# A change to a kernel

A Trainium2 kernel in Tile. Each change is traced through the code before it is run; then its result is given, and at the end why.

## The inputs

From the reference program:

~~~python
D_MODEL = 1024
BATCH = 1
SEQ = 512
DEPTH = 2
N_MIXERS = 2
NORM_EPS = 1e-6
D_RNN = 128 * round(4 * D_MODEL / (3 * 128))
LRU_BLOCKS = 16
LRU_BLOCK = D_RNN // LRU_BLOCKS
LRU_C = 8.0
CONV_WIDTH = 4
FOX_HEADS = 16
FOX_HEAD_DIM = D_MODEL // FOX_HEADS
QUERY_BLOCK = 128
PEER_HEADS = 8
PEER_KEYS = 128
PEER_EXPERTS = PEER_KEYS * PEER_KEYS
PEER_TOPK = 16
PEER_QDIM = 256
PEER_HALF = PEER_QDIM // 2
TOKEN_CHUNK = 128
kernel_name = 'hybrid_rglru_fox_peer_adaln'
~~~

The reference program's inputs, by name, type and shape:

~~~text
x: float32 [1, 512, 1024]
c: float32 [1, 1024]
l0_mix_norm_g: float32 [1024]
l0_mix_mod_w: float32 [1024, 3072]
l0_mix_mod_b: float32 [3072]
l0_lru_in_w: float32 [1024, 2816]
l0_lru_conv_w: float32 [4, 1408]
l0_lru_conv_b: float32 [1408]
l0_lru_ra_w: float32 [16, 88, 88]
l0_lru_ra_b: float32 [1408]
l0_lru_ri_w: float32 [16, 88, 88]
l0_lru_ri_b: float32 [1408]
l0_lru_lambda: float32 [1408]
l0_lru_out_w: float32 [1408, 1024]
l0_ffn_norm_g: float32 [1024]
l0_ffn_mod_w: float32 [1024, 3072]
l0_ffn_mod_b: float32 [3072]
l0_peer_q_w: float32 [1024, 2048]
l0_peer_subkey1: float32 [8, 128, 128]
l0_peer_subkey2: float32 [8, 128, 128]
l0_peer_u: float32 [16384, 1024]
l0_peer_v: float32 [16384, 1024]
l1_mix_norm_g: float32 [1024]
l1_mix_mod_w: float32 [1024, 3072]
l1_mix_mod_b: float32 [3072]
l1_fox_in_w: float32 [1024, 4112]
l1_fox_f_b: float32 [16]
l1_fox_q_norm_g: float32 [64]
l1_fox_k_norm_g: float32 [64]
l1_fox_out_w: float32 [1024, 1024]
l1_ffn_norm_g: float32 [1024]
l1_ffn_mod_w: float32 [1024, 3072]
l1_ffn_mod_b: float32 [3072]
l1_peer_q_w: float32 [1024, 2048]
l1_peer_subkey1: float32 [8, 128, 128]
l1_peer_subkey2: float32 [8, 128, 128]
l1_peer_u: float32 [16384, 1024]
l1_peer_v: float32 [16384, 1024]
~~~

## The kernel

This version passes the check below. Parts that the changes do not touch are left out, as marked.

~~~python
import itertools
import concourse.bass as bass
import concourse.tile as tile
from concourse import mybir
F32 = mybir.dt.float32
F32R = mybir.dt.float32r
BF = mybir.dt.bfloat16
F16 = mybir.dt.float16
I32 = mybir.dt.int32
U32 = mybir.dt.uint32
AF = mybir.ActivationFunctionType
OP = mybir.AluOpType
AX = mybir.AxisListType
PSUM = bass.MemoryType.PSUM
S = 512
# ... lines 16 to 31 left out
NEG = -3.0e38
# ... lines 33 to 61 left out
def setup(tc, ctx, g, x, c, out):
# ... lines 63 to 70 left out
    g.work = ctx.enter_context(pool(tc, name="work", bufs=2))
# ... lines 72 to 78 left out
    ji = offsets(g, g.work)
# ... lines 80 to 88 left out
def offsets(g, pool):
    ji = pool.tile([128, 128], I32, name="ji", tag="ji", bufs=1)
    g.nc.gpsimd.iota(ji, pattern=[[1, 128]], base=0, channel_multiplier=-1)
    return ji
# ... lines 93 to 98 left out
def x_loads(g, queue):
    g.xguard = pool(g.tc, name="xp", bufs=1, side="right")
    xp = g.xguard.__enter__()
    g.X = []
    g.xnext = g.outs.pop(0)
    for t in range(TC):
        xt = xp.tile([128, D], F32, name=f"x{t}")
        queue.dma_start(xt, g.xdram[t * 128:(t + 1) * 128, :])
        g.X.append(xt)
        yield
def store_x(g, t, half=None):
    ds = slice(0, D) if half is None else slice(half * 512, half * 512 + 512)
    g.tc.keep_in_program_order(g.nc.scalar.dma_start(g.xnext[t * 128:(t + 1) * 128, ds], g.X[t][:, ds]))
# ... lines 112 to 133 left out
        raw, bufs = self.g.wraw, 2
# ... lines 135 to 172 left out
def mod_gen(g, pool, mwT, sub, rows, bufs=2, pin=True, queue=None, ring=None, unit=1.2):
# ... lines 174 to 181 left out
    for k, r in enumerate(rows):
        wf = got.pop(0)
        dot = g.small.tile([128, 1], F32, name="mdot", tag="mdot")
        i = nc.vector.scalar_tensor_tensor(wf, wf, 1.0, g.sc, op0=OP.mult, op1=OP.mult, accum_out=dot)
        if pin:
            g.tc.keep_in_program_order(i)
        if KD <= r < 2 * KD:
            nc.vector.tensor_scalar(dot, dot, sub.b[:, r:r + 1], 1.0, op0=OP.add, op1=OP.add)
# ... lines 190 to 195 left out
def mod_pool(g, pool, mwT, sub, rows, bufs):
    nc = g.nc
    V, A, P = nc.vector, nc.scalar, nc.gpsimd
    pin = g.tc.keep_in_program_order
    if any(KD <= r < 2 * KD for r in rows):
        bg = pool.tile([128, KD], F32, name="mbg", tag="mbg", bufs=1)
        V.scalar_tensor_tensor(bg, sub.b[:, KD:2 * KD], 1.0, sub.g, op0=OP.add, op1=OP.mult)
    def summed(r, wf):
        dot = pool.tile([128, 1], F32, name="qdot", tag="qdot", bufs=4)
        pin(A.activation(wf, wf, AF.Copy, accum_out=dot))
        if KD <= r < 2 * KD:
            A.activation(sub.cols[r], dot, AF.Identity, scale=sub.g[:, r - KD:r - KD + 1], bias=bg[:, r - KD:r - KD + 1])
        else:
            A.activation(sub.cols[r], dot, AF.Identity, bias=sub.b[:, r:r + 1])
# ... lines 210 to 249 left out
def norm_first(g, mwT, sub):
    tc, nc = g.tc, g.nc
    V, A, T = nc.vector, nc.scalar, nc.tensor
# ... lines 253 to 257 left out
    with pool(tc, name="mw0", bufs=10) as mw, pool(tc, name="nw", bufs=2) as nw, \
# ... lines 259 to 282 left out
        V.scalar_tensor_tensor(bg, sub.b[:, KD:2 * KD], 1.0, sub.g, op0=OP.add, op1=OP.mult)
# ... lines 284 to 289 left out
        def dot(r):
            wf = rows.pop(r).rearrange("p a b -> p (a b)")
            d = nw.tile([128, 1], F32, name="dot", tag="dot", bufs=4)
            pin(V.scalar_tensor_tensor(wf, wf, 1.0, g.sc, op0=OP.mult, op1=OP.mult, accum_out=d))
            def column():
                if r < KD:
                    pin(A.activation(cols[r], d, AF.Identity, bias=sub.b[:, r:r + 1]))
                else:
                    k = r - KD
                    pin(A.activation(cols[r], d, AF.Identity, scale=sub.g[:, k:k + 1], bias=bg[:, k:k + 1]))
# ... lines 300 to 323 left out
        def finish(k):
            hk = nw.tile([128, S], F32, name="hk", tag="hk")
            pin(A.activation(hk, xt[k], AF.Identity, scale=cols[KD + k], bias=cols[k]))
# ... lines 327 to 350 left out
def normed_rows(g, nw, t, bufs=3):
    nc = g.nc
    V, A = nc.vector, nc.scalar
    X = g.X[t]
# ... lines 355 to 357 left out
    for i in range(2):
        A.activation(xn[:, half[i]], X[:, half[i]], AF.Square, scale=D ** -0.5, accum_out=ss[:, i:i + 1])
    ms = nw.tile([128, 1], F32, name="ms", tag="ms")
    V.tensor_scalar(ms, ss[:, 0:1], ss[:, 1:2], EPS, op0=OP.add, op1=OP.add)
    rs = nw.tile([128, 1], F32, name="rs", tag="rs")
    g.tc.keep_in_program_order(nc.gpsimd.tensor_tensor(rs, ms, g.mhalf, op=OP.pow))
    for i in range(2):
        V.tensor_scalar(xn[:, half[i]], X[:, half[i]], rs, None, op0=OP.mult)
    return xn
def squares(g, t, i):
# ... lines 368 to 372 left out
    g.tc.keep_in_program_order(g.nc.scalar.activation(xn[:, half], g.X[t][:, half], AF.Square, scale=D ** -0.5,
                                                      accum_out=ss[:, i:i + 1]))
def root(g, t):
    _, ss, ms, rs = g.rown[t]
    pin = g.tc.keep_in_program_order
    pin(g.nc.vector.tensor_scalar(ms, ss[:, 0:1], ss[:, 1:2], EPS, op0=OP.add, op1=OP.add))
    pin(g.nc.gpsimd.tensor_tensor(rs, ms, g.mhalf, op=OP.pow))
def scaled(g, t):
    xn, rs = g.rown[t][0], g.rown[t][3]
    for i in range(2):
        half = slice(i * D // 2, (i + 1) * D // 2)
        g.tc.keep_in_program_order(g.nc.vector.tensor_scalar(xn[:, half], g.X[t][:, half], rs, None, op0=OP.mult))
def norm(g, cols, ffn):
    tc, nc = g.tc, g.nc
    V, A, T = nc.vector, nc.scalar, nc.tensor
# ... lines 388 to 390 left out
    with pool(tc, name="hw", bufs=2) as nw, pool(tc, name="nps1", bufs=1, space=PSUM) as psum:
        if ffn:
            tc.keep_in_program_order(A.activation(g.spare[:, 0:1], g.mhalf, AF.Gelu))
        def finish(k, src, cs, act):
            n = cs.stop - cs.start
            hk = nw.tile([128, n], F32, name="hk", tag=f"hk{n}")
            A.activation(hk.rearrange("p (t c) -> p t c", c=128), src, AF.Identity, scale=cols[KD + k], bias=cols[k])
# ... lines 398 to 463 left out
def add_gated(g, t, cs, ps, grow):
    nc = g.nc
    n = cs.stop - cs.start
    tmp = g.work.tile([128, 512], F32, name="gt", tag="gt")
    pin = g.tc.keep_in_program_order
    pin(nc.vector.tensor_mul(tmp[:, :n], ps, grow[:, cs]))
    return lambda: pin(nc.vector.tensor_add(g.X[t][:, cs], g.X[t][:, cs], tmp[:, :n]))
# ... lines 471 to 526 left out
    def tile(self, *a, **k):
        self.n += 1
        return self.pools[(self.n - 1) % len(self.pools)].tile(*a, **k)
# ... lines 530 to 554 left out
def lru(g, h, head, conv, bias, lam, during, grow_fn, after):
    tc, nc = g.tc, g.nc
    V, A = nc.vector, nc.scalar
    with pool(tc, name="lruy", bufs=1) as ly:
# ... lines 559 to 561 left out
        with pool(tc, name="lru", bufs=1) as lp, pool(tc, name="lruw", bufs=2) as lw:
# ... lines 563 to 565 left out
            nc.sync.dma_start(gb, bias)
# ... lines 567 to 575 left out
            A.activation(th, az, AF.Tanh, scale=0.5)
            V.tensor_scalar(den, th, 3.0, None, op0=OP.add)
            V.reciprocal(den, den)
            V.tensor_scalar(u, th, -1.0, 1.0, op0=OP.mult, op1=OP.add)
# ... lines 580 to 589 left out
            with pool(tc, name="lps2", bufs=2, space=PSUM) as psum2:
# ... lines 591 to 594 left out
                def gates(chunks):
                    sg, T, m = {}, {}, {}
                    for o in chunks:
                        gh, gl = g.stream.take()
                        ins = [i for i in (o - 1, o, o + 1) if 0 <= i < NR]
                        for w in range(2):
# ... lines 601 to 607 left out
                            A.activation(sg[o, w], ps, AF.Tanh, scale=0.5, bias=gb[:, w, o:o + 1])
                    for o in chunks:
                        r = sg[o, 0]
                        T[o] = lw.tile([128, S], F32, name="T", tag="T")
                        A.activation(T[o], r, AF.Tanh, scale=sp2[:, o:o + 1], bias=sp2[:, o:o + 1])
                        A.activation(r, r, AF.Exp, scale=sp4[:, o:o + 1], bias=sp4[:, o:o + 1])
                    for o in chunks:
                        m[o] = lw.tile([128, S], F32, name="m", tag="m")
                        tc.keep_in_program_order(A.activation(m[o], T[o], AF.Sqrt, scale=0.25))
                    for o in chunks:
                        a, i_ = sg[o, 0], sg[o, 1]
                        V.scalar_tensor_tensor(m[o], a, 1.0, m[o], op0=OP.add, op1=OP.mult)
                        V.scalar_tensor_tensor(i_, i_, 1.0, xc[o], op0=OP.add, op1=OP.mult)
                        V.tensor_mul(m[o], m[o], i_)
                        hs = T[o]
                        V.tensor_tensor_scan(hs, a, m[o], 0.0, op0=OP.mult, op1=OP.add)
                        V.tensor_mul(hs, hs, ge[o])
                        split(g, yhi[:, o, :], ylo[:, o, :], hs)
                for j in range(NR):
# ... lines 627 to 631 left out
                    A.activation(xc[j], ps, AF.Identity, scale=cv[:, j, 3:4], bias=cv[:, j, 4:5])
                    for k in (2, 1, 0):
                        V.scalar_tensor_tensor(xc[j], xp[:, k:k + S], cv[:, j, k:k + 1], xc[j],
                                               op0=OP.mult, op1=OP.add)
# ... lines 636 to 661 left out
def atanh2(g, out, u, u2):
    V = g.nc.vector
    V.tensor_mul(u2, u, u)
    n = 8
    V.tensor_scalar(out, u2, 2.0 / (2 * n + 1), 2.0 / (2 * n - 1), op0=OP.mult, op1=OP.add)
    for k in range(n - 2, -1, -1):
        V.tensor_mul(out, out, u2)
        V.tensor_scalar(out, out, 2.0 / (2 * k + 1), None, op0=OP.add)
# ... lines 670 to 697 left out
def peer(g, norm_fn, u, v, grow_fn, query_rows, nq, last_rows, nd, cost):
    tc, nc = g.tc, g.nc
    V, A, T = nc.vector, nc.scalar, nc.tensor
# ... lines 701 to 706 left out
    with pool(tc, name="pk", bufs=1) as pk:
# ... lines 708 to 757 left out
        def search(hd):
# ... lines 759 to 762 left out
            for i in range(8):
                n = ROWN[i]
                V.tensor_tensor(cand[:, :, ROWO[i]:ROWO[i] + n], v2[:, :, 0:n],
                                v1[:, :, i:i + 1].to_broadcast([128, TC, n]), op=OP.add)
            V.tensor_tensor(cand[:, :, ROWO[8]:NCAND], v1[:, :, 8:16],
                            v2[:, :, 0:1].to_broadcast([128, TC, 8]), op=OP.add)
# ... lines 769 to 828 left out
        def fold(x, n, last):
            while n > 2:
                V.tensor_tensor(x[:, 0:n // 2, :], x[:, 0:n:2, :], x[:, 1:n:2, :], op=OP.add)
                n //= 2
            a, b = (x[:, i, :].rearrange("p (h k) -> p h k", h=PH) for i in range(2))
            V.tensor_tensor(last, a, b, op=OP.add)
# ... lines 835 to 875 left out
        def weights():
            ex = env["exp"] = rs.tile([128, TC, PH, TOPK], F32, name="exps")
            V.tensor_tensor(ex, top, top[:, :, :, 0:1].to_broadcast([128, TC, PH, TOPK]), op=OP.subtract)
            A.activation(ex, ex, AF.Exp)
            gs = env["sum"] = rs.tile([128, TC, PH], F32, name="sums")
            V.tensor_reduce(gs, ex, axis=AX.X, op=OP.add)
            V.reciprocal(gs, gs)
        def route(t):
# ... lines 884 to 891 left out
            if t >= nd - 1:
                ei = (pk if t >= nd else rt).tile([128, 128], I32, name="ei", tag="ei" if t >= nd else "back")
                V.scalar_tensor_tensor(ei, e[0], float(PK), e[1], op0=OP.mult, op1=OP.add)
                e.append(ei)
            yield RS * 1.1
        def looked_up(t, pu, pw, psum):
# ... lines 898 to 907 left out
            def fetch(j):
# ... lines 909 to 919 left out
                nc.gpsimd.indirect_dma_start(out=r, out_offset=None, in_=u,
                                             in_offset=bass.IndirectOffsetOnAxis(ap=eix[:, j:j + 1], axis=0))
# ... lines 922 to 930 left out
            for j in range(XT):
# ... lines 932 to 937 left out
                pin(V.scalar_tensor_tensor(r, r, 1.0, hn, op0=OP.mult, op1=OP.mult, accum_out=act[:, j:j + 1]))
# ... lines 939 to 950 left out
            V.tensor_reduce(most[own], back[own], axis=AX.X, op=OP.max, apply_absolute_value=True)
# ... lines 952 to 976 left out
        def dense_gates(t, pu, pw, psum, todo):
# ... lines 978 to 998 left out
            def products(n, p2, pg):
                st = pw.tile([128, 128, 16], F32, name="st", tag="st", bufs=3)
                for q in range(4):
# ... lines 1002 to 1010 left out
                    A.activation(st[:, :, q * 4:q * 4 + 4], gps.rearrange("p t e -> p e t"), AF.Copy, scale=1.0 / GSCALE)
# ... lines 1012 to 1037 left out
        def gathered(t, out):
# ... lines 1039 to 1041 left out
            def fetch(src, j):
                rows = env["gat"].tile([128, D], F32, name="rows", tag="gat")
                i = nc.gpsimd.indirect_dma_start(out=rows, out_offset=None, in_=src,
                                                 in_offset=bass.IndirectOffsetOnAxis(ap=ei[:, j:j + 1], axis=0))
# ... lines 1046 to 1053 left out
            for j in range(128):
                r = ahead.pop(0)
                tc.keep_in_program_order(
                    V.scalar_tensor_tensor(r, r, 1.0, hn, op0=OP.mult, op1=OP.mult, accum_out=act[:, j:j + 1]))
# ... lines 1058 to 1062 left out
            for j in range(128):
# ... lines 1064 to 1069 left out
                else:
                    i = V.scalar_tensor_tensor(acc, r, w, acc, op0=OP.mult, op1=OP.add)
# ... lines 1072 to 1114 left out
        with pool(tc, name="vw", bufs=2) as vw, pool(tc, name="vps", bufs=2, space=PSUM) as psum:
# ... lines 1116 to 1192 left out
            for t in range(TC - 1, -1, -1):
# ... lines 1194 to 1199 left out
                for d in range(2):
# ... lines 1201 to 1204 left out
                    add = add_gated(g, t, ds, acc[t][d] if t < nd else rest[t - nd][0][:, ds], env["grow"])
                    if t:
                        add()
                        if g.outs:
                            squares(g, t, d)
                    else:
                        late.append(add)
                for d, add in enumerate(late):
                    add()
                    if not g.outs:
                        store_x(g, t, d)
                if not g.outs:
                    if t:
                        store_x(g, t)
                elif t:
                    if t < TC - 1:
                        scaled(g, t + 1)
                    root(g, t)
                    if t == 1:
                        g.stream.more(1)
            g.order = range(TC - 1, -1, -1)
def log_sigmoid(g, lp, z, n):
    V, A = g.nc.vector, g.nc.scalar
    a, b, c, d = (lp.tile([n, S], F32, name=f"ls{i}", tag=f"ls{i}") for i in range(4))
    A.activation(a, z, AF.Abs)
    A.activation(a, a, AF.Tanh, scale=0.5)
    V.tensor_scalar(b, a, 3.0, None, op0=OP.add)
    V.reciprocal(b, b)
    V.tensor_scalar(a, a, -1.0, 1.0, op0=OP.mult, op1=OP.add)
    V.tensor_mul(a, a, b)
    atanh2(g, c, a, b)
    V.tensor_scalar(d, z, 0.0, None, op0=OP.min)
    V.tensor_sub(d, d, c)
    return d
def fox_plan(wqk, wv, wf, wog, out_w):
    blk = (KD, 128)
    vp = out_plan(wv, KD)
    plan = vp[:KD // 4] + [(wf, blk, 1)] + vp[KD // 4:] + [(wog[j], blk, 1) for j in range(LATE)]
    plan += [(wqk[j], blk, 2) for j in range(KD)] + [(wog[j], blk, 1) for j in range(LATE, KD)]
    return plan + out_plan(out_w, KD)
def fox(g, norm_fn, fb, qg, kg, during, grow_fn, after):
    tc, nc = g.tc, g.nc
    V, A, T = nc.vector, nc.scalar, nc.tensor
    cx = g.dram.tile([FH, 2, 4, S], F32R, name="cx")
    with pool(tc, name="foxy", bufs=1) as fy:
        y = fy.tile([128, KD, S], F32, name="y")
        eguard = pool(tc, name="eps", bufs=2, space=PSUM)
        eps = eguard.__enter__()
        order = list(g.order)
        with pool(tc, name="fox", bufs=1) as fp:
            steps = norm_fn()
            hhi, hlo = h = next(steps)
            vt = fp.tile([128, TC, D], F32, name="vt")
            def values(half, own, psum, ws, between=None):
                acc = {t: psum.tile([128, 512], F32, name="vacc", tag="vacc", bufs=2) for t in own}
                for i in range(KD // 2):
                    if len(ws) == i:
                        ws.append(g.stream.take(0))
                    whi, wlo = ws[i]
                    if between and i == 2:
                        between()
                    for k in (2 * i, 2 * i + 1):
                        for t in own:
                            ts = slice(t * 128, (t + 1) * 128)
                            T.matmul(acc[t], hhi[:, k, ts], whi[:, k % 2, :], start=(k == 0), stop=False)
                            T.matmul(acc[t], hhi[:, k, ts], wlo[:, k % 2, :], start=False, stop=False)
                            T.matmul(acc[t], hlo[:, k, ts], whi[:, k % 2, :], start=False, stop=(k == KD - 1))
                for t in own:
                    A.activation(vt[:, t, half * 512:half * 512 + 512], acc[t], AF.Copy, scale=0.5)
            ws = []
            values(0, order[:2], eps, ws, lambda: next(steps))
            for _ in steps:
                pass
            qgc = fp.tile([128, 1], F32, name="qgc")
            nc.sync.dma_start(qgc, qg)
            kgc = fp.tile([128, 1], F32, name="kgc")
            nc.sync.dma_start(kgc, kg)
            V.tensor_scalar(qgc, qgc, FE ** -0.5, None, op0=OP.mult)
            fbc = fp.tile([FH, 1], F32, name="fbc")
            nc.sync.dma_start(fbc, fb)
            sel = fp.tile([128, 128 + NU * 4 - 2], F32, name="sel")
            V.memset(sel, 0.0)
            for hd in range(2):
                r = NU * 4 - 2 + hd
                V.memset(sel[hd * 64:hd * 64 + 64, r:r + 1], 1.0)
            def chosen(i, u):
                r = NU * 4 - 2 - u * 4 - i * 2
                return sel[:, r:r + 128]
            selT = fp.tile([128, 2, NU, 128], F32R, name="selT")
            mask = fp.tile([128, 128], F32, name="mask")
            V.tensor_scalar(mask, offsets(g, g.work), 0.5, -1.0e30, op0=OP.is_gt, op1=OP.mult)
            with pool(tc, name="foxf", bufs=1) as ff, \
                    pool(tc, name="fps0", bufs=1, space=PSUM) as psum:
                values(0, order[2:], psum, ws)
                ps = psum.tile([128, S], F32, name="pacc", tag="acc")
                wf, = g.stream.take()
                for k in range(KD):
                    for x in h:
                        T.matmul(ps, wf[:, k, :], x[:, k, :], start=(k == 0 and x is hhi), stop=(k == KD - 1 and x is hlo))
                z = ff.tile([FH, S], F32, name="z")
                A.activation(z, ps[32:32 + FH], AF.Copy)
                V.scalar_tensor_tensor(z, ps[:FH], fbc, z, op0=OP.add, op1=OP.add)
                lf = log_sigmoid(g, ff, z, FH)
                one = ff.tile([FH, S], F32, name="one")
                V.tensor_tensor(one, z, z, op=OP.is_equal)
                cum = ff.tile([FH, S], F32, name="cum")
                V.tensor_tensor_scan(cum, one, lf, 0.0, op0=OP.mult, op1=OP.add)
                oner = ff.tile([FH, S], F32R, name="oner")
                V.tensor_copy(oner, one)
                ch = ff.tile([FH, S], F32R, name="ch")
                cl = ff.tile([FH, S], F32R, name="cl")
                split(g, ch, cl, cum)
                nch = ff.tile([FH, S], F32R, name="nch")
                ncl = ff.tile([FH, S], F32R, name="ncl")
                V.tensor_scalar(nch, ch, -1.0, None, op0=OP.mult)
                V.tensor_scalar(ncl, cl, -1.0, None, op0=OP.mult)
                for side, rows in enumerate(((oner, oner, ch, cl), (nch, ncl, oner, oner))):
                    for i, r in enumerate(rows):
                        tc.keep_in_program_order(nc.gpsimd.dma_start(cx[:, side, i, :], r))
                for i in range(2):
                    for u in range(NU):
                        ps = psum.tile([128, 128], F32, name="selps", tag="selps", bufs=2)
                        T.transpose(ps, chosen(i, u), g.ident)
                        A.activation(selT[:, i, u, :], ps, AF.Copy)
                ws = []
                values(1, order[:2], eps, ws)
                values(1, order[2:], psum, ws)
            eguard.__exit__(None, None, None)
            with pool(tc, name="foxw", bufs=2) as fw, \
                    pool(tc, name="fps", bufs=2, space=PSUM) as psum:
                def heads_norm(parts):
                    n = S // NU
                    ss = psum.tile([128, n], F32, name="ssq", tag="n", bufs=1)
                    raw = []
                    for i, gc in enumerate(parts):
                        ps = proj_t(g, psum, h)
                        sq = fw.tile([128, S], F32, name="sq", tag="sq", bufs=1)
                        A.activation(sq, ps, AF.Square)
                        r = fw.tile([128, S], F32, name="raw", tag=f"raw{i}")
                        A.activation(r, ps, AF.Copy, scale=gc)
                        for u in range(NU):
                            T.matmul(ss, chosen(i, u), sq[:, u * n:(u + 1) * n], start=(i == 0 and u == 0),
                                     stop=(i == 1 and u == NU - 1))
                        raw.append(r)
                    V.tensor_scalar(ss, ss, 1.0 / FE, EPS, op0=OP.mult, op1=OP.add)
                    V.reciprocal(ss, ss)
                    A.activation(ss, ss, AF.Sqrt)
                    rh = fw.tile([128, n], F32R, name="rh", tag="rh", bufs=1)
                    rl = fw.tile([128, n], F32R, name="rl", tag="rl", bufs=1)
                    split(g, rh, rl, ss)
                    out = []
                    for i, r in enumerate(raw):
                        b = psum.tile([128, S], F32, name="rsb", tag="n", bufs=1)
                        for u in range(NU):
                            us = slice(u * n, (u + 1) * n)
                            T.matmul(b[:, us], selT[:, i, u, :], rh, start=True, stop=False)
                            T.matmul(b[:, us], selT[:, i, u, :], rl, start=False, stop=True)
                        V.tensor_mul(r, r, b)
                        out.append(r)
                    return out
                def gate(j):
                    if j < LATE:
                        A.activation(y[:, j, :], proj_t(g, psum, h), AF.Tanh, scale=0.5)
                    else:
                        sg = fw.tile([128, S], F32, name="sg", tag="sq", bufs=1)
                        A.activation(sg, proj_t(g, psum, h), AF.Tanh, scale=0.5)
                        V.scalar_tensor_tensor(y[:, j, :], sg, 1.0, y[:, j, :], op0=OP.add, op1=OP.mult)
                bg = Background(*during(fw))
                for j in range(LATE):
                    gate(j)
                    bg.pump(1.2)
                def prepare(j):
                    qn, kn = heads_norm((qgc, kgc))
                    stacks = []
                    for par in range(2):
                        own = slice(par * 64, par * 64 + 64)
                        oth = slice(64 - par * 64, 128 - par * 64)
                        hd = j * 2 + par
                        qs = fw.tile([128, S], F32R, name="qs", tag="qs", bufs=4)
                        qx = fw.tile([68, S], F32R, name="qx", tag="qx", bufs=4)
                        A.activation(qs[own], qn[own], AF.Copy)
                        V.tensor_sub(qs[oth], qn[own], qs[own])
                        A.activation(qx[0:64], qn[own], AF.Copy)
                        nc.gpsimd.dma_start(qx[64:68], cx[hd, 0])
                        stacks.append([qs, qx])
                    for par in range(2):
                        own = slice(par * 64, par * 64 + 64)
                        oth = slice(64 - par * 64, 128 - par * 64)
                        hd = j * 2 + par
                        ks = fw.tile([128, S], F32R, name="ks", tag="ks", bufs=4)
                        kx = fw.tile([68, S], F32R, name="kx", tag="kx", bufs=4)
                        A.activation(ks[own], kn[own], AF.Copy)
                        A.activation(ks[oth], kn[own], AF.Copy)
                        V.tensor_sub(kx[0:64], kn[own], ks[own])
                        nc.gpsimd.dma_start(kx[64:68], cx[hd, 1])
                        stacks[par] += [ks, kx]
                    return stacks
                def attend(j, stacks):
                    vh = fw.tile([128, TC, 128], F32R, name="vh", tag="vh")
                    vl = fw.tile([128, TC, 128], F32R, name="vl", tag="vl")
                    split(g, vh, vl, vt[:, :, j * 128:(j + 1) * 128])
                    for par in range(2):
                        own = slice(par * 64, par * 64 + 64)
                        qs, qx, ks, kx = stacks[par]
                        pth = fw.tile([128, TC, S], F32R, name="pth", tag="pth", bufs=1)
                        ptl = fw.tile([128, TC, S], F32R, name="ptl", tag="ptl", bufs=1)
                        for qb in range(TC):
                            n = (qb + 1) * 128
                            qsl = slice(qb * 128, n)
# ... lines 1414 to 1422 stand in the diff
                            V.reciprocal(l, l)
                            V.tensor_scalar(p[:, :n], p[:, :n], l, None, op0=OP.mult)
                            tp = psum.tile([128, TC, 128], F32, name="tp", tag="tp")
                            for kb in range(qb + 1):
                                T.transpose(tp[:, kb, :], p[:, kb * 128:kb * 128 + 128], g.ident)
                            split(g, pth[:, :qb + 1, qsl], ptl[:, :qb + 1, qsl], tp[:, :qb + 1, :])
                        o = psum.tile([128, S], F32, name="o", tag="o", bufs=1)
                        for kb in range(TC):
                            qsl = slice(kb * 128, S)
                            T.matmul(o[:, qsl], vh[:, kb, :], pth[:, kb, qsl], start=(kb == 0), stop=False)
                            T.matmul(o[:, qsl], vh[:, kb, :], ptl[:, kb, qsl], start=False, stop=False)
                            T.matmul(o[:, qsl], vl[:, kb, :], pth[:, kb, qsl], start=False, stop=(kb == TC - 1))
                        if j < LATE:
                            V.scalar_tensor_tensor(y[own, j, :], y[own, j, :], 1.0, o[own], op0=OP.add, op1=OP.mult)
                        else:
                            A.activation(y[own, j, :], o[own], AF.Copy)
                        bg.pump(1.2)
                ready = [prepare(0)]
                bg.pump(1.2)
                ready.append(prepare(1))
                for j in range(KD):
                    attend(j, ready[j])
                    if j + 2 < KD:
                        ready.append(prepare(j + 2))
                        bg.pump(1.2)
                    else:
                        bg.finish()
                        if j == KD - 1:
                            grow = grow_fn(psum)
                        n = (KD - LATE) // 2
                        for i in range(LATE + (j + 2 - KD) * n, LATE + (j + 3 - KD) * n):
                            gate(i)
        finish_mixer(g, y, KD, grow, after)
def model(tc, *aps):
    from contextlib import ExitStack
    a = dict(zip(NAMES, aps))
    g = Ctx()
    subs = ("l0_mix", "l0_ffn", "l1_mix", "l1_ffn")
    with ExitStack() as ctx:
        setup(tc, ctx, g, a["x"], a["c"], a["out"])
        mods = {p: Ctx() for p in subs}
        for p, m in mods.items():
            m.g = g.const.tile([128, KD], F32, name="gain_" + p)
            m.b = g.const.tile([128, 3 * KD], F32, name="bias_" + p)
            m.gate = g.const.tile([128, KD], F32, name="gate_" + p)
            m.cols = [g.const.tile([128, 1], F32, name=f"col_{p}{r}") for r in range(2 * KD)]
            m.cols += [m.gate[:, r:r + 1] for r in range(KD)]
        def vectors(*ps):
            for p in ps:
                tc.nc.sync.dma_start(mods[p].b, a[p + "_mb"])
                tc.nc.sync.dma_start(mods[p].g, a[p + "_g"])
        vectors(subs[0])
        first = [r + o for r in range(8) for o in (0, 8)]
        gate = range(16, 24)
        every = (*first, *gate)
        def mod(p, pool, rows=(*first, *gate), bufs=2, queue=tc.nc.gpsimd, ring=None):
            return mod_gen(g, pool, a[p + "_mw"], mods[p], rows, bufs, bufs < 8, queue, ring, 1.45 if ring else 1.2)
        def queried(p, pool, rows):
            return mod_pool(g, pool, a[p + "_mw"], mods[p], list(rows), QROWS)
        def grow(p):
            return lambda psum: row_of(g, psum, mods[p].gate, "grow")
        def normed(p):
            return lambda: norm(g, mods[p].cols, p.endswith("ffn"))
        def arg(p, *names):
            return [a[p + n] for n in names]
        g.stream = Stream(g, lru_plan(*arg("lru_", "in", "gates", "out"))
                          + peer_plan(*arg("l0_", "qw", "sk", "uT", "vp"))
                          + fox_plan(*arg("fox_", "qk", "v", "f", "og", "out"))
                          + peer_plan(*arg("l1_", "qw", "sk", "uT", "vp")))
        def flat(n):
            return a[n].rearrange("c e a b -> (c e) (a b)")
        g.stream.folded = a["fox_f"]
        h, head = norm_first(g, a["l0_mix_mw"], mods["l0_mix"])
        vectors(*subs[1:])
        lru(g, h, head, *arg("lru_", "conv", "bias", "lam"),
            lambda p: (mod("l0_mix", p, gate, MB), mod("l0_ffn", p, first, MB), mod("l1_mix", p, every[:AT], MB)),
            grow("l0_mix"), lambda p: ())
        peer(g, normed("l0_ffn"), flat("l0_u"), flat("l0_v"), grow("l0_ffn"),
             lambda p: (queried("l0_ffn", p, gate), queried("l1_mix", p, every[AT:])), 30 / 15, None, 3, PUMP)
        fox(g, normed("l1_mix"), *arg("fox_", "fb", "qg", "kg"), lambda p: (mod("l1_ffn", p, first[M1:], 1),),
            grow("l1_mix"), lambda p: (later(2.4), mod("l1_ffn", p, first[:M1], 4)))
        peer(g, normed("l1_ffn"), flat("l1_u"), flat("l1_v"), grow("l1_ffn"),
             lambda p: (queried("l1_ffn", p, gate),), 9 / 15, None, 3, PUMP)
        drop_x(g)
def layouts(inp):
# ... lines 1508 to 1524 left out
    def pairs(a, b):
        return C(np.stack([a, b], axis=2))
# ... lines 1527 to 1556 left out
    for l in ("l0", "l1"):
        w = blocks(f[l + "_peer_q_w"])
        o[l + "_qw"] = pairs(w[0::2], w[1::2])
        sk = np.stack([f[l + "_peer_subkey1"], f[l + "_peer_subkey2"]], axis=1)
# ... lines 1561 to 1566 left out
NAMES = ["x", "c",
         *(p + s for p in ("l0_mix", "l0_ffn", "l1_mix", "l1_ffn") for s in ("_mw", "_mb", "_g")),
         *("lru_" + n for n in ("in", "conv", "bias", "gates", "lam", "out")),
# ... lines 1570 to 1584 left out
~~~

## The check

Each version is built for the chip and then run in the instruction-level simulator with its race detector on. The run must end, and the outputs must be finite and agree with the reference within bounds. A version can fail by a data race, a semaphore race, a deadlock, NaN or inf, wrong values, a read of memory that it has not written, or a refusal by the build. The simulator fills memory that was never written with NaN and refuses most reads of bytes that still belong to an earlier tile. Tile gives a tile its slot at its first write; tiles of one tag take their slots in the order in which the code first writes them, while other ready work may be reordered; a deadlock over slots is found when the kernel is built.

## Change 1, to the kernel above

~~~diff
--- before.py
+++ after.py
@@ -1414,9 +1414,8 @@
                             s = psum.tile([128, S], F32, name="s", tag="s")
                             T.matmul(s[:, :n], qs[:, qsl], ks[:, :n], start=True, stop=False)
                             T.matmul(s[:, :n], qx[:, qsl], kx[:, :n], start=False, stop=True)
-                            V.tensor_add(s[:, qsl], s[:, qsl], mask)
                             nm = fw.tile([128, 1], F32, name="nm", tag="nm")
-                            V.tensor_reduce(nm, s[:, :n], axis=AX.X, op=OP.max, negate=True)
+                            V.tensor_tensor_reduce(out=s[:, qsl], in0=s[:, qsl], in1=mask, scale=-1.0, scalar=3e38, op0=OP.add, op1=OP.min, accum_out=nm)
                             p = fw.tile([128, S], F32, name="p", tag="p")
                             l = fw.tile([128, 1], F32, name="l", tag="l")
                             A.activation(p[:, :n], s[:, :n], AF.Exp, bias=nm, accum_out=l)
~~~

### Trace

1. The diff has one hunk, inside `attend`, in the `qb` loop. It removes `V.tensor_add(s[:, qsl], s[:, qsl], mask)`. It keeps the `nm` tile (SBUF, tag `nm`, two slots). It removes `V.tensor_reduce(nm, s[:, :n], ..., op=OP.max, negate=True)`. It adds one `V.tensor_tensor_reduce` that reads `s[:, qsl]` (PSUM) and `mask` (SBUF), writes `s[:, qsl]` in place, and writes `nm` through `accum_out`, with `scale=-1.0`, `scalar=3e38`, `op0=OP.add`, `op1=OP.min`. No tag, pool or shape changes.

2. Operand legality. `s[:, qsl]` is [128, 128] fp32 in PSUM; `mask` is [128, 128] fp32 in SBUF, so one tensor input is in PSUM, and the Trainium skill's PSUM page allows at most one for VectorE. The output is 4-byte in PSUM. `nm` is [128, 1] fp32 in SBUF. All start at partition 0. The limit 3e38 lies below the fp32 maximum of about 3.4e38. Shapes agree at `qb=0` (columns 0:128), `qb=1` (128:256) and `qb=3` (384:512). Whether the builder accepts `min` here is not printed; nothing printed forbids it.

3. Ordering. Does the following ScalarE read still wait? `A.activation(p[:, :n], s[:, :n], AF.Exp, bias=nm, accum_out=l)` reads both outputs, and Tile tracks both tiles. The matmul with `stop=True` precedes as a tracked write of `s`. `nm` is written before its first read and rotates over two slots as before. In-place access is element for element with equal patterns, so no shifted overlap arises. No unordered pair appears.

4. The range of the maximum. The old reduction covered `s[:, :n]`; the new one covers only the diagonal 128 columns. At `qb=0`, n=128, so nothing is lost. At `qb=3`, columns 0:384 are left out. Is that fatal? Softmax is unchanged by any per-row shift, provided no exponential overflows and the sum of the row does not vanish. Every row keeps its own diagonal element unmasked. The added term is `cum[q] - cum[k]`, a sum of log-sigmoids, never positive for k ≤ q, and q and k are normalised per head. An earlier column would have to exceed the diagonal maximum by about 88 to overflow; the gains are not printed, but ordinary ones do not come near. This narrowing is tolerable.

5. The sign. The shift must be minus the maximum. With `mask` equal to 0 or -1.0e30, `s + mask` has maximum M over allowed columns. Scaling by -1 and taking the minimum gives -M, and masked entries become +1e30, which the minimum ignores. So `nm = -M`, the intended bias, when `scale` applies after `op0`.

6. What lands in `out`? The question is whether `out` holds the sum or the scaled sum. The call has one `scale` between `op0` and the reduction, and the natural reading is `out = (in0 op0 in1) * scale`, with `accum_out` reducing that same stream from `scalar`. The Trainium skill does not say. Under that reading, `s[:, qsl]` holds `-(s + mask)`: row 0 of `qb=0` has column 0 equal to -s and columns 1:128 at about +1e30. The Exp still uses default scale 1, with bias -M.

7. Following that row: exp(1e30 - M) is +inf for 127 columns, so `l` is +inf. `V.reciprocal(l, l)` gives 0, and `V.tensor_scalar(p[:, :n], p[:, :n], l, ...)` forms inf * 0, a NaN. The transposes carry it into `tp`, then `split` writes it to `pth`, and the `o` matmuls spread it. Rows 0 to 126 of each block contain masked columns; only row 127 has none, and there the scores are merely negated. At `qb=3` rows 384 to 510 suffer the same.

8. The alternative readings. If `scale` multiplied `in0` before the add, masked entries would be -1e30, the minimum would be near -1e30, every exponential would be 0, `l` would be 0, its reciprocal inf, and 0 * inf NaN again. Only if `scale` touched the reduced stream alone, leaving `out` as `s + mask`, would the Exp see right scores, and the narrowed maximum of step 4 would then be harmless.

9. Weighing. Space, ordering and legality give no fault. The decisive access is the in-place `out=s[:, qsl]` with `scale=-1.0`. Two of three readings give infinity or NaN on every schedule, beginning at the first query block. The forecast is a non-finite value in the attention probabilities; the remaining doubt is whether `out` escapes the scale.

Verdict before the run: it produces NaN or inf (chance of passing: 36 in 100).

### Result

The version produced NaN or inf.

~~~text
NonfiniteError: dt.float32@s_15640_set:[[512, 128], [1, 128]]_acted has 8139 nonfinite elements, 49.676513671875%
~~~

## Trying a fix

Steps 6 and 7 found it. The message's [[512, 128], [1, 128]] is `s[:, :n]` at `qb=0`; 8128 of its 8139 nonfinite elements match the masked triangle, the other 11 likely negated far scores. `out` needs scale 1.0, so `nm` must be negated separately.

~~~diff
--- before.py
+++ after.py
@@ -1416,5 +1416,6 @@
                             T.matmul(s[:, :n], qx[:, qsl], kx[:, :n], start=False, stop=True)
                             nm = fw.tile([128, 1], F32, name="nm", tag="nm")
-                            V.tensor_tensor_reduce(out=s[:, qsl], in0=s[:, qsl], in1=mask, scale=-1.0, scalar=3e38, op0=OP.add, op1=OP.min, accum_out=nm)
+                            V.tensor_tensor_reduce(out=s[:, qsl], in0=s[:, qsl], in1=mask, scale=1.0, scalar=-3e38, op0=OP.add, op1=OP.max, accum_out=nm)
+                            V.tensor_scalar(nm, nm, -1.0, None, op0=OP.mult)
                             p = fw.tile([128, S], F32, name="p", tag="p")
                             l = fw.tile([128, 1], F32, name="l", tag="l")
~~~

With scale 1.0, `s[:, qsl]` holds the masked scores, and the maximum from -3e38, negated in place, gives the Exp its bias. Masked terms become 0 and `l` keeps at least one term of 1. Tile tracks `nm` through both writes, and no slot or space is added. The maximum still omits earlier columns; per-head normalisation and non-positive decay make overflow unlikely. The unprinted gains and the builder's acceptance of `max` here remain small doubts. Chance of passing: 88 in 100.

The patched version produced NaN or inf.

~~~text
NonfiniteError: dt.float32@s_15655_set:[[512, 128], [1, 256]]_acted has 18 nonfinite elements, 0.054931640625%
~~~

### A second try, on top of the first

The first fault is gone: `qb=0` now passes, and the patched part fails at `qb=1`, where [[512, 128], [1, 256]] is `s[:, :n]` with n=256 and 18 of 32768 results are nonfinite. The first patch fell short because it trusted step 4. `nm` still comes from columns 128:256 alone, while the Exp also reads columns 0:128. The likely cause is an earlier allowed score exceeding the diagonal block's maximum by more than about 88, so its exponential overflows; the query and key gains that permit this are not printed. The change set this off by replacing the reduction over `s[:, :n]`. The repair must include the earlier columns in the shift. Reducing only those into `l`, which the Exp overwrites later, keeps the fused diagonal operation and needs no new tile; a wider `mask` would need more space.

~~~diff
--- before.py
+++ after.py
@@ -1417,7 +1417,11 @@
                             nm = fw.tile([128, 1], F32, name="nm", tag="nm")
                             V.tensor_tensor_reduce(out=s[:, qsl], in0=s[:, qsl], in1=mask, scale=1.0, scalar=-3e38, op0=OP.add, op1=OP.max, accum_out=nm)
-                            V.tensor_scalar(nm, nm, -1.0, None, op0=OP.mult)
                             p = fw.tile([128, S], F32, name="p", tag="p")
                             l = fw.tile([128, 1], F32, name="l", tag="l")
+                            if qb:
+                                V.tensor_reduce(l, s[:, :qb * 128], axis=AX.X, op=OP.max, negate=True)
+                                V.scalar_tensor_tensor(nm, nm, -1.0, l, op0=OP.mult, op1=OP.min)
+                            else:
+                                V.tensor_scalar(nm, nm, -1.0, None, op0=OP.mult)
                             A.activation(p[:, :n], s[:, :n], AF.Exp, bias=nm, accum_out=l)
                             V.reciprocal(l, l)
~~~

For `qb` above 0, `l` first holds minus the earlier maximum, and the minimum with the negated diagonal maximum gives minus the maximum over all n columns. No exponent is then above 0, and each row keeps a term of 1. Tile orders the Exp's later write of `l` after that read; the slot is taken slightly earlier but adds no space. The remaining risk is an unexpected meaning of the fused operation's reduction. Chance of passing: 89 in 100.

The patched version passed the check.

The run confirms that the signed scores with a maximum over all n columns pass; the patched version was not run on a chip. The patch cures both faults. It keeps the fused add and reduction on the diagonal block. It gives up the negation inside that operation, and needs one more Vector instruction on [128, 1] values at `qb=0`. At later blocks it needs two more, one of them a reduction over the earlier columns. So it no longer has fewer Vector instructions than the kernel before the change: there are two at `qb=0`, as before, and three instead of two at later blocks. The printed code shows no other place to mend. The gains behind the large scores remain unprinted.

## Why change 1 failed

Two rules decide the case. `scale` in `tensor_tensor_reduce` applies to the stored output as well as to the reduced stream; the run with scale 1.0, which made the first query block finite, bears this out. A chip that stores the scaled sum would be harmed too, because the signs are wrong in the arithmetic itself.

The second fault is in the shift. A softmax shift may be any value only while no exponential overflows and the sum of the row does not vanish. No score that the Exp reads may therefore exceed the subtracted value by more than about 88. The maximum over all those columns always meets this; a maximum over some of them needs a bound on the rest. The decay term is never positive for earlier keys, but it does not bound the products of queries and keys. Before the change, the separate `V.tensor_add` kept the sign and `V.tensor_reduce` covered `s[:, :n]`.

The trace in hindsight. The forecast was right, by the right cause. Steps 6 and 7 decided it; the reading in step 6 was a guess among three, which the runs settle, and the build also accepted the operands left open in step 2. Step 4 is false in "This narrowing is tolerable", and step 8 in "would then be harmless": with the sign mended, the second query block still overflowed, and the patched version passed once the earlier columns were in the shift. For the same reason step 5 is false in "the intended bias" for every block after the first, since its M covers the diagonal columns alone. Step 9 is false in "Two of three readings" and in its "remaining doubt": the third reading would have failed as well, at the second query block. The first try's forecast repeated that error.

Step 8 is also false in "every exponential would be 0": row 127 has no masked column, so under that reading its exponentials need not vanish. Step 7 holds in "merely negated" for the first block only: in later blocks row 127 would mix raw earlier columns with negated diagonal ones. Step 7 also names only the masked columns as infinite, while at least 11 allowed elements were nonfinite too, in rows that the message does not name. The reported values are already nonfinite at the activation, before the reciprocal and product of step 7.

To carry over. When a fused elementwise-and-reduce with a scale replaces separate instructions, check what it stores in `out` as well as in the accumulator, whether each later reader allows for the scale over every column it reads, and whether the reduction still covers all of those columns or, where it does not, what bounds the columns left out.
